# Two-layer hybrid block: modulated retention followed by gated linear recurrence

A Trainium2 kernel in Tile, and a series of changes to it. Each change is traced through the code, then its result is given.

The kernel projects tokens for a retention layer, runs the chunked retention forwards and backwards, and then runs a gated linear recurrence with its output projection. Operands are split into a rounded high part and a low remainder, and three matmuls per tile recover the precision. The `Seven` steps form each projection from seven block products: `prep` writes weight tiles into six `cb` slots, `room` counts the free ones, and `use` issues the matmuls. Between steps `mod_do` builds modulation vectors on the vector engine in `acc` tiles, `mod_sum` reduces them on the tensor engine into the single `md` bank, and `mod_cols_done` reads that bank some ticks later. The step loop runs under `tc.manual_schedule()`, so each queue follows the order of the code, while the framework adds the waits for data and for slots.

## The inputs

The reference program's inputs, by name, type and shape:

~~~text
x: float32 [1, 1024, 1024]
c: float32 [1, 1024]
ctx: float32 [1, 256, 1024]
c_ctx: float32 [1024]
mod_w: float32 [2, 1024, 3072]
mod_b: float32 [2, 3072]
norm_pre: float32 [2, 1024]
norm_post: float32 [2, 1024]
ret_w_in: float32 [1, 1024, 6144]
ret_log_decay: float32 [1, 2, 4]
ret_gn: float32 [1, 2048]
ret_w_out: float32 [1, 2048, 1024]
lru_w_in: float32 [1, 1024, 2560]
lru_conv_w: float32 [1, 4, 1280]
lru_conv_b: float32 [1, 1280]
lru_w_a: float32 [1, 2, 10, 128, 128]
lru_b_a: float32 [1, 2, 1280]
lru_w_x: float32 [1, 2, 10, 128, 128]
lru_b_x: float32 [1, 2, 1280]
lru_lambda: float32 [1, 2, 1280]
lru_w_out: float32 [1, 1280, 1024]
~~~

## The kernel

This version passes the check below. Parts that the changes do not touch are left out, as marked.

~~~python
from contextlib import ExitStack
import numpy as np
import concourse.bass as bass
import concourse.tile as tile
from concourse import mybir
from concourse._compat import with_exitstack
F = mybir.dt.float32
R = mybir.dt.float32r
BF = mybir.dt.bfloat16
AF = mybir.ActivationFunctionType
ALU = mybir.AluOpType
PSUM = bass.MemoryType.PSUM
DRAM = bass.MemoryType.DRAM
P = 128
D = 1024
KT = D // P
SEQ = 1024
CTX = 256
NTOK = SEQ + CTX
H = 4
DK = 256
DV = 512
C = 256
NB = 10
EPS = 1e-6
GAP = 4
XW = SEQ + GAP + CTX
NBIG = 10
WARM = 28
C_EYE = 0
C_ONE = C_EYE + P
C_RELF = C_ONE + P
C_RELB = C_RELF + 2 * C
C_EYE2 = C_RELB + 2 * C
C_POS = C_EYE2 + 2 * C
C_END = C_POS + 9
V_C = 0
V_NP = V_C + 2 * KT
V_SH = V_NP + 2 * KT
V_SC = V_SH + 2 * KT
V_GA = V_SC + 2 * KT
V_PO = V_GA + 2 * KT
V_GN = V_PO + 2 * KT
V_CW = V_GN + 16
V_CB = V_CW + 4 * NB
V_BA = V_CB + NB
V_BX = V_BA + 2 * NB
V_LAM = V_BX + 2 * NB
V_END = V_LAM + 2 * NB
@with_exitstack
def hybrid_kernel(ctx: ExitStack, tc: tile.TileContext, x, cx, cst, rope, par, ldec,
                  mod0, modw, wru, wro, wlx, wlg, wgt, wlo, out):
    nc = tc.nc
    V, A, G, T, S = nc.vector, nc.scalar, nc.gpsimd, nc.tensor, nc.sync
    def pool(name, stack=ctx, space=None, side="left"):
        kw = {"side": side} if space is None else {"space": space}
        return stack.enter_context(tc.tile_pool(name=name, bufs=1, reuse_waits="tile", **kw)
                                   if space is not DRAM else tc.tile_pool(name=name, bufs=1, **kw))
    def split_l(eng, lo, full, hi):
        eng.tensor_tensor(lo, full, hi.bitcast(F), ALU.subtract)
# ... lines 61 to 63 left out
    def big(shape, dt, name):
        return bigp.tile(shape, dt, tag="big", name=name, bufs=NBIG)
    dq = [[dp.tile([P, 2, C], F, name=f"dq{h}_{c}") for c in range(5)] for h in range(H)]
    dk = [[dp.tile([P, 2, C], F, name=f"dk{h}_{c}") for c in range(5)] for h in range(H)]
    dkt = [[dp.tile([P, 2, DK], F, name=f"dkt{h}_{c}") for c in range(5)] for h in range(H)]
    dv = [[dp.tile([P, 2, DV], F, name=f"dv{h}_{c}") for c in range(5)] for h in range(H)]
    dg = [[dp.tile([P, 4, C], F, name=f"dg{h}_{c}") for c in range(5)] for h in range(H)]
    dmask = [dp.tile([P, 2, C], F, name=f"dmask{h}") for h in range(H)]
    dgn = [dp.tile([1, D], F, name=f"dgn{i}") for i in range(3)]
    dx1 = [dp.tile([P, D], F, name=f"dx1{t}") for t in range(8)]
    dog = dp.tile([P, 8, NB - 2, P], F, name="dog")
    dy = [[dp.tile([P, 4, 512], F, name=f"dy{g}{a}") for a in range(2)] for g in range(2)]
    dh = [dp.tile([P, 4, 512], F, name=f"dh{i}") for i in range(2)]
    prm = per.tile([P, V_END], F, name="prm")
    S.dma_start(prm, par)
    cmisc = per.tile([P, 2 * P], F, name="cmisc")
# ... lines 80 to 82 left out
    decs = per.tile([P, H, 8], F, name="decs")
    cd = per.tile([P, H, 2], F, name="cd")
    spc = per.tile([P, 2, 2 * NB], F, name="spc")
    gcol = per.tile([P, 2, 2, 2, KT], F, name="gcol")
    gcols = per.tile([P, 2, KT], F, name="gcols")
    act = per.tile([P, KT, 2], F, name="act")
    A.activation(act, prm[:, V_C:V_C + 2 * KT].rearrange("p (k w) -> p k w", w=2), AF.Silu)
    def gm(layer, which, kind):
        return gcol[:, layer, which, kind, :]
    def rms_rstd(ss):
        V.tensor_scalar(ss, ss, 1.0 / D, EPS, ALU.mult, ALU.add)
        A.activation(ss, ss, AF.Sqrt)
        V.reciprocal(ss, ss)
    GN = (512, 512, 256)
    class Tokens:
        def __init__(self, name):
            self.t = {}
            self.name = name
# ... lines 101 to 107 left out
        def at(self, i, g, k, n=1):
            if g == 2:
                return self.t[g, i][:, k:k + n, :]
            return self.t[g, k // 4, i][:, k % 4:k % 4 + n, :]
        def seg(self, i, g, k, lo, n):
            return self.at(i, g, k)[:, 0, lo:lo + n]
# ... lines 114 to 116 left out
    def w1_load(h, u, raw=None, pair=None):
        if raw is None:
            raw = wp.tile([P, D], F, tag="raw", name="raw", bufs=2)
        S.dma_start(raw, wru[h, u])
        if pair is not None:
            return raw, pair[:, 0], pair[:, 1]
        both = wp.tile([P, 2, D], R, tag="tw", name="w", bufs=5)
        return raw, both[:, 0], both[:, 1]
# ... lines 125 to 135 left out
    def w1_unit(h, u):
        w = w1_load(h, u)
        w1_split(u, w)
        return w[1:]
    epa_st = ExitStack()
    cs = pool("cs", epa_st, side="right").tile([P, 2, SEQ], F, name="cs")
# ... lines 142 to 147 left out
    def pbank(name, bufs=6):
        return psa.tile([P, 512], F, tag="pp", name=name, bufs=bufs)
# ... lines 150 to 157 left out
    def squares(xts, junk, ss, js):
        for j in js:
            A.activation(junk(), xts[j], AF.Square, accum_out=ss[:, j:j + 1])
# ... lines 161 to 167 left out
    def transpose_k(ps, xts, k):
        for j, xt in enumerate(xts):
            T.transpose(ps[:, j * P:(j + 1) * P], xt[:, k * P:(k + 1) * P], ident)
# ... lines 171 to 188 left out
    def sp_x():
        return sp.tile([P, D], F, tag="xt", name="xt", bufs=4)
    def sp_y():
        return sp.tile([P, 512], F, tag="y", name="y", bufs=4)
    def sp_junk():
        return sp.tile([P, D], BF, tag="y", name="junk", bufs=4)
    rstd0 = per.tile([P, 10], F, name="rstd0")
    def load_mod(k):
        mw = sp.tile([P, KT, 2 * P], F, tag="mw", name="mw", bufs=3)
        S.dma_start(mw, mod0[k])
        return mw
    def mod_mul(acc, mw):
        for kt in range(KT):
            o, a = acc[:, kt % 2, :], act[:, kt, 0:1]
# ... lines 203 to 206 left out
        V.tensor_tensor(acc[:, 0, :], acc[:, 0, :], acc[:, 1, :], ALU.add)
    def mod_cols(ps, acc):
        for s_ in range(2):
            T.matmul(ps[:, 2 * s_:2 * s_ + 2], acc[:, 0, s_ * P:(s_ + 1) * P], ones[:, 0:2], start=True, stop=True)
    npg = per.tile([P, KT], F, name="npg")
    V.scalar_tensor_tensor(npg, prm[:, V_SC:V_SC + KT], 1.0, prm[:, V_NP:V_NP + KT], ALU.add, ALU.mult)
    def mod_done(k, sh, gn_):
        A.activation(gm(0, 0, 0)[:, k:k + 1], gn_, AF.Identity, bias=npg[:, k:k + 1], scale=prm[:, V_NP + k:V_NP + k + 1])
        A.activation(gm(0, 0, 1)[:, k:k + 1], sh, AF.Identity, bias=prm[:, V_SH + k:V_SH + k + 1])
# ... lines 216 to 220 left out
    def mod_step(k):
        accl[k] = sp_y().rearrange("p (a b) -> p a b", a=2)
        mod_mul(accl[k], mws.pop(k))
    def mod_close(k):
        ps = psa.tile([P, 512], F, tag=("kt", "md")[bool(k)], name="ps_c")
        mod_cols(ps, accl.pop(k))
        mod_done(k, ps[:, 0:1], ps[:, 2:3])
    def modulate0(k):
        t = xT[k // 4][:, k % 4, :]
        modulate(t, t, 0, k, A, V if k == 7 else G)
# ... lines 231 to 249 left out
    warm = psa.tile([P, 512], F, tag="md", name="warm")
    for i in range(WARM):
        if i == WARM // 2:
            ps0 = psa.tile([P, 512], F, tag="kt", name="ps_c")
# ... lines 254 to 258 left out
    def split_a(i, **kw):
        w1_split(UN0[i], unw[i], 0, 512, **kw)
    def split_b(i, **kw):
        w1_split(UN0[i], unw[i], 512, **kw)
# ... lines 263 to 331 left out
    def kdec(h, d, tt):
        return decs[:, h, 4 * d + tt:4 * d + tt + 1]
    def qdec(h, d, tt):
        return decs[:, h, 4 * d + 2 + tt:4 * d + 3 + tt]
# ... lines 336 to 343 left out
    def finish_g(pool_, h, u, g, ps, tag, bufs, put=S.dma_start):
        n = GN[g]
        sgu = pool_.tile([P, 512], F, tag=tag, name="sgu", bufs=bufs)
# ... lines 347 to 352 left out
    def g_unit(pool_, h, u, groups):
        w = w1_unit(h, 8 + u)
        for g in groups:
            g_piece(pool_, h, u, g, w, "sgu", 3)
    with ExitStack() as st:
        ep = None
        def mod_mul1(acc, mw, k, w):
            if k == 0:
                V.tensor_scalar(acc, mw, act[:, k, w:w + 1], None, ALU.mult)
            else:
                V.scalar_tensor_tensor(acc, mw, act[:, k, w:w + 1], acc, ALU.mult, ALU.add)
        def mod_vec(layer, kind, vecs):
            accs = [ep.tile([P, D], F, tag=f"acc{w}", name="acc") for w in vecs]
            for k in range(KT):
                mw = ep.tile([P, D], F, tag="mwl", name="mwl", bufs=2)
# ... lines 368 to 371 left out
        def mod_sum(layer, kind, vecs, accs, lo=0, n=D, then=None):
            m, k0 = n // P, lo // P
            ps = psa.tile([P, 512], F, tag="md", name="ps_m")
            ps = ps[:, 0:4 * m].rearrange("p (w b c) -> p w b c", w=2, c=2)
            for w, acc in enumerate(accs):
                for k in range(m):
                    T.matmul(ps[:, w, k], acc[:, k * P:(k + 1) * P], ones[:, 0:2], start=True, stop=True)
            if then:
                then(lambda: mod_cols_done(layer, kind, vecs, ps, m, k0))
            else:
                mod_cols_done(layer, kind, vecs, ps, m, k0)
# ... lines 383 to 394 left out
        def decays():
            ct = ep.tile([P, 3, 2 * C], F, name="ct")
            S.dma_start(ct, cst[:, C_RELF:C_POS].rearrange("p (a b) -> p a b", a=3))
            pos = ep.tile([P, 9], F, name="pos")
            S.dma_start(pos, cst[:, C_POS:C_END])
            lg = ep.tile([P, 2 * H], F, name="lg")
            S.dma_start(lg, ldec.partition_broadcast(P))
            V.scalar_tensor_tensor(lg, lg, -1.0, lg, ALU.mult, ALU.min)
            for h in range(H):
                lf, lb = lg[:, h:h + 1], lg[:, H + h:H + h + 1]
                m = ep.tile([P, 2 * C], F, tag="m", name="m", bufs=2)
# ... lines 406 to 414 left out
        def rates():
            sm_ = ep.tile([P, 4, 2 * NB], F, name="spl")
# ... lines 417 to 443 left out
        def finish_kq(h, g, kq, pse):
            n = GN[g]
            dst = dq[h] if kq else dk[h]
            o2 = epa.tile([P, 2, 512], F, tag="o2", name="o2", bufs=2)
# ... lines 448 to 453 left out
            for t in range(2):
                for eo in range(2):
                    r[t, eo] = epa.tile([P, 512], F, tag="rr", name="rr", bufs=4)
# ... lines 457 to 462 left out
        def k_tokens(h, g, o2):
            for j in range(GN[g] // C):
                ps = psa.tile([P, 2, DK], F, tag="kt", name="kt")
# ... lines 466 to 469 left out
                kt = epa.tile([P, 2, DK], F, tag="ktok", name="ktok", bufs=2)
                A.activation(kt, ps, AF.Copy)
                S.dma_start(dkt[h][0 if g == 2 else 1 + 2 * g + j], kt)
        def v_stage(h, chunks, between=None):
            un = [w1_unit(h, 4 + u) for u in range(4)]
            for c in chunks:
# ... lines 476 to 478 left out
                ev = ep.tile([P, 2, DV], F, tag="ev", name="ev", bufs=2)
# ... lines 480 to 510 left out
        def next_mod():
            mod_sum(0, 0, (1,), accs.pop())
            accs.append(mod_vec(0, 1, (1,)))
# ... lines 514 to 516 left out
        def ep_s(dt=F, n=512):
            return ep.tile([P, n], dt, tag="sgu", name="y", bufs=3)
        xt_ = wp.tile([P, 2, D], F, tag="tw", name="xt", bufs=5)
# ... lines 520 to 522 left out
        squares(xts, lambda: ep.tile([P, D], BF, tag="sgu", name="junk", bufs=3), rstd0[:, 8:10], range(2))
# ... lines 524 to 528 left out
        def rr(name="rr", dt=F):
            return ep.tile([P, 512], dt, tag="rr", name=name, bufs=8)
        def cb(shape, dt=R, name="cb"):
            return ep.tile(shape, dt, tag="cb", name=name, bufs=6)
        raws_ = [0]
        def raw_w(h, u):
            raws_[0] += 1
            if raws_[0] % 2:
                raw = wp.tile([P, D], F, tag="raw", name="raw", bufs=2)
            else:
                raw = ep.tile([P, D], F, tag="rw", name="raw", bufs=2)
            S.dma_start(raw, wru[h, u])
            return raw
        def store(n, dst, src):
            later(n, lambda: S.dma_start(dst, src))
        def unit_cb(h, u):
            raw, wh, wl = raw_w(h, u), cb([P, D]), cb([P, D])
            w1_split(u, (raw, wh, wl), on=(V, V, G)[u % 3])
            return wh, wl
        def keys(h, c, o):
            ps = pbank("kt").rearrange("p (a b) -> p a b", a=2)
            for tt in range(2):
                for e in range(2):
                    T.transpose(ps[:, tt, e * P:(e + 1) * P], o[e][:, tt * P:(tt + 1) * P], ident)
            kt = rr("ktok").rearrange("p (a b) -> p a b", a=2)
            A.activation(kt, ps, AF.Copy)
            store(1, dkt[h][c], kt)
        def ctx_unit(ps, w):
            for k in range(KT):
                for i, (w_, x_) in enumerate(((0, 0), (0, 1), (1, 0))):
                    T.matmul(ps, w[w_][:, k * P:(k + 1) * P], hT.at(x_, 2, k)[:, 0, :],
                             start=k == 0 and i == 0, stop=k == KT - 1 and i == 2)
        def ctx_done(h, kind, u, ps, scale=1.0):
            o = rr("ctx").rearrange("p (a b) -> p a b", a=2)
            if kind == "g":
                A.activation(o, ps, AF.Silu)
                store(1, dg[h][0][:, u:u + 2, :], o)
            else:
                A.activation(o, ps, AF.Copy, scale=scale)
                store(1, (dk if kind == "k" else dq)[h][0], o)
                if kind == "k":
                    later(4, lambda: keys(h, 0, (o[:, 0], o[:, 1])))
        waiting = []
        def later(n, fn):
            waiting.append([n, fn])
        def tick():
            for w in waiting:
                w[0] -= 1
            for w in [w for w in waiting if w[0] <= 0]:
                waiting.remove(w)
                w[1]()
        w = w1_unit(0, 11)
        g_piece(ep, 0, 3, 0, w, "rr", 8)
        hT.alloc(2)
        modulated(xts, 2, pbank, rr)
        g_piece(ep, 0, 3, 1, w, "rr", 8)
        for i in range(2):
            S.dma_start(dh[i], hT.t[1, 0, i].bitcast(F))
        prods = {"B11": [hT.t[0, 0, i] for i in range(2)], "B21": [hT.t[0, 1, i] for i in range(2)],
                 "B22": [hT.t[1, 1, i] for i in range(2)]}
        for nm in ("T2", "T1", "T3", "T4"):
            prods[nm] = [big([P, 4, 512], R, nm) if nm == "T4" else
                         ep.tile([P, 4, 512], R, name=nm) if nm == "T3" and i else
                         wp.tile([P, 4, 512], R, tag="tw", name=nm, bufs=5) for i in range(2)]
# ... lines 593 to 612 left out
        for u in range(4):
            wv = unit_cb(0, 4 + u)
            for j in range(2):
                for k in (2 * u, 2 * u + 1):
                    for i, (x_, w_) in enumerate(((0, 0), (0, 1), (1, 0))):
                        T.matmul(psv[j], hT.seg(x_, 2, k, j * P, P), wv[w_][:, (k % 2) * 512:(k % 2 + 1) * 512],
                                 start=k == 0 and i == 0, stop=k == KT - 1 and i == 2)
            tick()
        sums(2)
# ... lines 622 to 630 left out
            ctx_done(0, "g", u, ps)
            tick()
        class Seven:
            ORDER = ("A11", "A12", "S2", "S1", "S3", "S4", "A22", "A21")
            LO = {"A11": 1, "A12": 1, "S2": 1, "S1": 1, "S3": 1, "S4": 1, "A22": 1, "A21": 1}
            def __init__(self, h, kind, u):
                self.h, self.kind, self.u = h, kind, u
                self.v = kind == "v"
                self.slots = 2 if self.v else 1
                self.scale = DK ** -0.5 if kind == "k" else 1.0
                self.w, self.c, self.q, self.s2 = {}, {}, [], []
            def load(self, i):
                raw = raw_w(self.h, self.u + i)
                self.q += [raw] if self.v else [raw[:, j * 512:(j + 1) * 512] for j in range(2)]
            def prep(self, nm):
                on = (V, G)[self.LO[nm]]
                if self.v:
                    hi, lo = cb([P, D]), cb([P, D])
                else:
                    both = cb([P, 2, 512])
                    hi, lo = both[:, 0], both[:, 1]
                self.w[nm] = hi, lo
                for n in range(0, 512 * self.slots, 512):
                    a1, a2, b1, b2 = ([q[:, n:n + 512] for q in self.q] + [None] * 3)[:4]
                    src = {"A11": a1, "A12": a2, "A21": b1, "A22": b2}.get(nm)
                    if src is None:
                        if nm == "S4":
                            src = self.s2.pop(0)
                            V.tensor_tensor(src, a2, src, ALU.subtract)
                        else:
                            src = ep.tile([P, 512], F, tag="s", name="s", bufs=4)
                            if nm == "S3":
                                V.tensor_tensor(src, a1, b1, ALU.subtract)
                            else:
                                V.tensor_tensor(src, b1, b2, ALU.add)
                            if nm == "S2":
                                V.tensor_tensor(src, src, a1, ALU.subtract)
                                self.s2.append(src)
                    h_, l_ = hi[:, n:n + 512], lo[:, n:n + 512]
                    A.activation(h_, src, AF.Copy)
                    split_l(on, l_, src, h_)
            def banks(self, nm):
                return [pbank(nm) for _ in range(self.slots)]
            def mm(self, pss, nm, bt, first=True):
                w, x = self.w[nm], prods[bt]
                for b, ps in enumerate(pss):
                    for j in range(self.slots):
                        for k in range(4):
                            for i, (w_, x_) in enumerate(((0, 0), (0, 1), (1, 0))):
                                flags = dict(start=first and j == 0 and k == 0 and i == 0, stop=k == 3 and i == 2,
                                             skip_group_check=True)
                                if self.v:
                                    o = (2 * b + j) * P
                                    T.matmul(ps[:, j * C:(j + 1) * C], x[x_][:, k, o:o + P],
                                             w[w_][:, k * C:(k + 1) * C], **flags)
                                else:
                                    T.matmul(ps, w[w_][:, k * P:(k + 1) * P], x[x_][:, k, :], **flags)
            def ctx(self, e):
                ws = [self.w[nm] for nm in (("A11", "A12"), ("A21", "A22"))[e]]
                if self.v or e == 0:
                    self.px = pbank("ps_x").rearrange("p (a b) -> p a b", a=2)
                for j in range(self.slots):
                    for k in range(KT):
                        w, kk = ws[k // 4], k % 4
                        for i, (w_, x_) in enumerate(((0, 0), (0, 1), (1, 0))):
                            flags = dict(start=k == 0 and i == 0, stop=k == KT - 1 and i == 2)
                            if self.v:
                                T.matmul(self.px[:, j], hT.seg(x_, 2, k, j * P, P), w[w_][:, kk * C:(kk + 1) * C],
                                         **flags)
                            else:
                                T.matmul(self.px[:, e], w[w_][:, kk * P:(kk + 1) * P], hT.at(x_, 2, k)[:, 0, :],
                                         **flags)
                if self.v:
                    o = rr("ev").rearrange("p (a b) -> p a b", a=2)
                    A.activation(o, self.px, AF.Copy)
                    store(1, dv[self.h][0][:, :, e * C:(e + 1) * C], o)
                elif e:
                    ctx_done(self.h, self.kind, self.u - 8 if self.kind == "g" else self.u, self.px, self.scale)
            def keep(self, pss):
                out = []
                for ps in pss:
                    out.append(rr("keep"))
                    A.activation(out[-1], ps, AF.Copy, scale=self.scale)
                return out
            def plus(self, pss, kept):
                for ps, t in zip(pss, kept):
                    if self.scale == 1.0:
                        V.tensor_tensor(t, ps, t, ALU.add)
                    else:
                        V.scalar_tensor_tensor(t, ps, self.scale, t, ALU.mult, ALU.add)
                return kept
            def use(self, nm):
                if nm == "A11":
                    self.pa = self.banks("pa")
                    self.mm(self.pa, nm, "B11")
                    self.r1 = self.keep(self.pa)
                elif nm == "A12":
                    pb = self.banks("pb")
                    self.mm(pb, nm, "B21")
                    self.done(0, 0, self.plus(pb, self.r1))
                    self.ctx(0)
                elif nm == "S2":
                    self.mm(self.pa, nm, "T2", False)
                    self.u2 = self.keep(self.pa)
                elif nm == "S1":
                    self.pc = self.banks("pc")
                    self.mm(self.pc, nm, "T1")
                    self.r5 = self.keep(self.pc)
                elif nm == "S3":
                    self.mm(self.pa, nm, "T3", False)
                    self.done(1, 1, self.plus(self.pa, self.r5))
                elif nm == "S4":
                    self.mm(self.pc, nm, "B22", False)
                    self.done(0, 1, self.plus(self.pc, self.u2))
                elif nm == "A22":
                    self.mm(self.pa, nm, "T4", False)
                    self.done(1, 0, self.pa)
                else:
                    self.ctx(1)
            def done(self, i, g, ts):
                h, raw = self.h, (i, g) == (1, 0)
                if self.kind == "v":
                    for b, t in enumerate(ts):
                        if raw:
                            t, ps = rr("ev"), t
                            A.activation(t, ps, AF.Copy)
                        store(1, dv[h][1 + 2 * g + b][:, :, i * C:(i + 1) * C], t.rearrange("p (a b) -> p a b", a=2))
                elif self.kind == "g":
                    o = rr("sgu") if raw else ts[0]
                    A.activation(o, ts[0], AF.Silu)
                    for j in range(2):
                        store(1, dg[h][1 + 2 * g + j][:, self.u - 8 + i, :], o[:, j * C:(j + 1) * C])
                else:
                    self.c[i, g] = ts[0]
                    if (0, g) in self.c and (1, g) in self.c:
                        self.rotate(g, self.c[0, g], self.c[1, g])
            def rotate(self, g, ce, co):
# ... lines 768 to 781 left out
                if self.kind == "k":
                    for j in range(2):
                        later(5 + j, lambda j=j: keys(self.h, 1 + 2 * g + j, [o[:, j * C:(j + 1) * C] for o in (t0, ce)]))
        work = [Seven(h, kind, u) for h in range(1, H) for kind, u in
                (("k", 0), ("q", 2), ("v", 4), ("g", 8), ("g", 10))[:3 if h == H - 1 else 5]]
        steps = [(w, nm) for w in work for nm in Seven.ORDER]
        MP = 256
        mods = [(l, kind, vecs, lo, MP) for l, kind, vecs in ((0, 2, (0, 1)), (1, 0, (0, 1)), (1, 1, (0, 1)), (1, 2, (0,)))
                for lo in range(0, D, MP)]
        mod_steps = [(m, k) for m in mods for k in range(KT + 1)]
        mod_raw = {}
        accs = {}
        def mod_load(i):
            (l, kind, vecs, lo, n), k = mod_steps[i]
            if k < KT:
                mod_raw[i] = ep.tile([P, n], F, tag="mwl", name="mwl", bufs=3)
                A.dma_start(mod_raw[i], modw[l, k * P:(k + 1) * P, kind * D + lo:kind * D + lo + n])
        def mod_do(i):
            m, k = mod_steps[i]
            if k == KT:
                a_ = accs.pop(m)
                mod_sum(*m[:3], a_, *m[3:], lambda fn: later(2, fn))
                return
            if k == 0:
                accs[m] = [ep.tile([P, m[4]], F, tag=f"acc{w}", name="acc", bufs=1) for w in m[2]]
            mw = mod_raw.pop(i)
            for w, acc in zip(m[2], accs[m]):
                mod_mul1(acc, mw, k, w)
        mod_i = mod_at = 0
        MGAP = 1
        for i in range(3):
            mod_load(i)
        seven_order = ExitStack()
        seven_order.enter_context(tc.manual_schedule())
        made, room, raws_free = 0, 6, 4
        held = []
        loads = [(w, i) for w in work for i in range(4 if w.v else 2)]
        def load_raws():
            nonlocal raws_free
            while loads and raws_free:
                w, i = loads.pop(0)
                w.load(i)
                raws_free -= 1
        def preps():
            nonlocal made, room, raws_free
            while made < len(steps):
                nw, nn = steps[made]
                need = {"A11": 1, "A12": 2}.get(nn, 4) if nw.v else 4
                if nw.slots > room or len(nw.q) < need:
                    break
                nw.prep(nn)
                room -= nw.slots
                made += 1
                if nn == "A21":
                    raws_free += 4 if nw.v else 2
            load_raws()
        load_raws()
        preps()
        for si, (w, nm) in enumerate(steps):
            if made <= si:
                preps()
            w.use(nm)
            if si == len(steps) - 4:
                gate0 = w1_unit(3, 8)
            if si == len(steps) - 2:
                for i in range(2):
                    t = big([P, 4, 512], R, "hT10")
                    S.dma_start(t.bitcast(F), dh[i])
                    hT.t[1, 0, i] = t
                gate1 = w1_load(3, 9)
            held.append(w.slots)
            if nm not in ("A11", "A22"):
                room += sum(held)
                held = []
            preps()
            tick()
            for i in range({"v": 3, "g": 2}.get(w.kind, int(nm in ("A11", "A12", "S2", "S1", "A21")))):
                if mod_i < len(mod_steps):
                    if mod_steps[mod_i][1] == KT and si < mod_at + MGAP:
                        break
                    mod_at = si
                    mod_do(mod_i)
                    mod_i += 1
                    if mod_i + 2 < len(mod_steps):
                        mod_load(mod_i + 2)
            assert si + 1 < len(steps) or mod_i == len(mod_steps)
        while waiting:
            tick()
    epa_st.close()
    p3 = ExitStack()
    p2 = ExitStack()
    b2p = pool("big2", p3, side="right")
    ra = pool("retA", p2, side="right")
    def big2(shape, dt, name):
        return b2p.tile(shape, dt, tag="big2", name=name, bufs=2)
    def raw2(name, src):
        raw = ra.tile([P, 2, C], F, tag="raw2", name=name, bufs=3)
        S.dma_start(raw, src)
        return raw
    def raw4(name):
        return ra.tile([P, D], F, tag="raw4", name=name, bufs=2)
    def raw_v(h, c):
        raw = raw4("vraw").rearrange("p (a b) -> p a b", a=2)
        S.dma_start(raw, dv[h][c])
        return raw
    def load_v(h, c, raw=None, on=None):
        raw = raw_v(h, c) if raw is None else raw
        vh = ra.tile([P, 2, DV], R, tag="vh", name="vh", bufs=2)
        vl = ra.tile([P, 2, DV], R, tag="vl", name="vl", bufs=2)
        A.activation(vh, raw, AF.Copy)
        split_l(on or G, vl, raw, vh)
        return vh, vl
    def split_qk(pool_, raw, nm, bufs, on=None):
        qh = pool_.tile([P, 2, C], R, tag=nm + "h", name=nm + "h", bufs=bufs)
        ql = pool_.tile([P, 2, C], R, tag=nm + "l", name=nm + "l", bufs=bufs)
        A.activation(qh, raw, AF.Copy)
        split_l(on or G, ql, raw, qh)
        return qh, ql
    def load_q(h, c, raw=None, on=None):
        return split_qk(ra, raw2("qraw", dq[h][c]) if raw is None else raw, "q", 2, on)
    def load_kd(h, d, c, raw=None):
        if raw is None:
            raw = raw2("ktraw", dkt[h][c])
        kd = (ra if d else rc).tile([P, 2, 2, DK], R, tag="kd", name="kd")
# ... lines 906 to 923 left out
    def state_of(table, h):
        if h not in table:
            table[h] = {"t": big2([P, 2, DV], F, "stB") if table is stB else rc.tile([P, 2, DV], F, name="stF"),
                        "new": True}
        else:
            table[h]["new"] = False
        return table[h]
    def state_both(d):
        both = big2([P, 2, 2, DV], R, "sB") if d else first_sf.pop() if first_sf else new_sf()
        return both[:, 0], both[:, 1]
    def new_sf():
        return rc.tile([P, 2, 2, DV], R, name="sF")
# ... lines 936 to 949 left out
    BC = (0, 4, 3, 2, 1)
# ... lines 951 to 957 left out
    def back_step(bank, h, i):
        c = BC[i]
        if c:
            qq = bq.pop((h, i))
            for qt in range(2):
                ps = q_state(bank, qq, spB[h], qt)
                o = ra.tile([P, DV], F, tag="opart", name="opart", bufs=8)
# ... lines 965 to 973 left out
    def put_later(dst, src):
        puts.append((dst, src))
# ... lines 976 to 995 left out
    def fwd_load(h, c, raws=(None, None)):
# ... lines 997 to 999 left out
        if (h, c) == (0, 0):
            kk = ra.tile([P, 2, 2, C], R, tag="kd", name="kT")
        else:
            kk = rc.tile([P, 2, 2, C], R, name="kT")
# ... lines 1004 to 1011 left out
    def back_raws(h, i):
        c = BC[i]
        return (raw2("qraw", dq[h][c]) if c else None, raw2("ktraw", dkt[h][c]) if c != 1 else None,
                raw_v(h, c) if c != 1 else None)
# ... lines 1016 to 1041 left out
    def bank_m(name):
        return psm.tile([P, 512], F, tag="m", name=name, bufs=4)
    def bank_a(name):
        return psa2.tile([P, 512], F, tag="a", name=name, bufs=2)
    def bank_y(name):
        return psy.tile([P, 512], F, tag="y", name=name, bufs=2)
    yac, wo = {}, {}
    h2 = Tokens("h2")
    def raw_wo(h, k, raw=None):
        raw = raw4("woraw") if raw is None else raw
        S.dma_start(raw, wro[(4 * h + k) * P:(4 * h + k + 1) * P, :])
        return raw
    def load_wo(h, k, raw=None):
# ... lines 1055 to 1059 left out
        wo[h, k] = w
    def out_proj(s, qt, later=False):
        oh, ol = s.og[qt]
        t = 2 * s.c + qt
# ... lines 1064 to 1081 left out
    class Finish:
        def __init__(self, t):
            self.t = t
            self.y = yac[t // 2][:, t % 2, :]
            self.ss = rd.tile([P, 2], F, tag="ssl", name="ssl", bufs=6)
        def load(self):
            t = self.t
            self.xt = raw4("xt")
            S.dma_start(self.xt, cx[t * P:(t + 1) * P, :] if t < 2 else x[(t - 2) * P:(t - 1) * P, :])
        def load_gate(self):
            t = self.t
            if t in (0, 2):
                gn[0] = rd.tile([P, D], F, tag="gn", name="gn")
                S.dma_start(gn[0], dgn[0 if t else 1].rearrange("o d -> (o d)").partition_broadcast(P))
        def square(self, i):
            junk = rd.tile([P, D], BF, tag="t2", name="junk", bufs=4)
            A.activation(junk, self.y, AF.Square, accum_out=self.ss[:, i:i + 1])
# ... lines 1099 to 1107 left out
        def store(self):
            if self.t >= 2:
                G.dma_start(dx1[self.t - 2], self.y)
# ... lines 1111 to 1115 left out
    def convert(c, xn, ks=range(0, KT, 2), lo_on=(V, G), bank=bank_a, later=False):
# ... lines 1117 to 1121 left out
        for k in ks:
            ps = bank("xnT").rearrange("p (a b) -> p a b", a=2)
            y = rd.tile([P, 512], F, tag="t2", name="y", bufs=4).rearrange("p (a b) -> p a b", a=2)
# ... lines 1125 to 1144 left out
    def in_v(j):
        return ra.tile([P, D], F, tag=("vh", "vl")[j], name="xnl", bufs=2)
    def load_mask(h):
        m = rc.tile([P, 2 * C], F, tag="mask", name="mask")
        S.dma_start(m, dmask[h].rearrange("p a b -> p (a b)"))
        return m
    seq = [(h, c) for h in range(H) for c in range(5)]
    mask = load_mask(0)
    def scores(s, between=None):
# ... lines 1154 to 1161 left out
        sf = rd.tile([P, 2 * C], F, tag="t2", name="sf", bufs=4)
        sh = rc.tile([P, 2 * C], R, tag="sch", name="sch")
        sl = rc.tile([P, 2 * C], R, tag="scl", name="scl")
# ... lines 1165 to 1175 left out
    def load_sg(s):
        s.sg = rc.tile([P, 4, C], F, tag="sg", name="sg")
        S.dma_start(s.sg, dg[s.h][s.c])
    def within(s, qt):
# ... lines 1180 to 1189 left out
        else:
            op = rd.tile([P, DV], F, tag="t2", name="o0", bufs=4)
            V.tensor_copy(op, o)
        s.os.append(op)
    def stats(s, qt):
        if qt == 0:
            s.mv = rd.tile([P, 2, 2], F, tag="mv", name="mv", bufs=3)
        bs = rd.tile([P, 6], F, tag="bs", name="bs", bufs=3)
        V.bn_stats(bs, s.os[qt])
        V.bn_aggr(s.mv[:, qt], bs)
    def root(s):
        s.rs = rd.tile([P, 2, 2], F, tag="rs", name="rs", bufs=3)
        V.tensor_scalar(s.rs[:, :, 0], s.mv[:, :, 1], EPS, None, ALU.add)
        A.activation(s.rs[:, :, 0], s.rs[:, :, 0], AF.Sqrt)
# ... lines 1204 to 1209 left out
    def gated(s):
        s.og, ogs = [], []
        for qt in range(2):
# ... lines 1213 to 1215 left out
            og = rd.tile([P, 4, P], F, tag="t2", name="og", bufs=4)
            V.tensor_tensor(og, pt_, s.sg[:, :, qt * P:(qt + 1) * P], ALU.mult)
            oh = rd.tile([P, 4, P], R, tag="oh", name="oh", bufs=2)
            A.activation(oh, og, AF.Copy)
            ogs.append((oh, og))
        for oh, og in ogs:
            ol = rd.tile([P, 4, P], R, tag="ol", name="ol", bufs=2)
# ... lines 1223 to 1300 left out
    wraw = {0: raw_wo(h, 0, ra.tile([P, D], F, tag="kd", name="woraw"))}
# ... lines 1302 to 1304 left out
    def xn_pair():
        return [[ra.tile([P, D], F, tag="kd", name="xnl")],
                [ra.tile([P, DV], F, tag="opart", name="xnl", bufs=8) for _ in range(2)]]
    def xn_v():
        return [[in_v(j)] for j in range(2)]
    def fin(c, j):
        return fins.get((c, j))
    late = None
    for c in range(5):
# ... lines 1314 to 1321 left out
        def piece():
            if pieces:
                pieces.pop(0)()
# ... lines 1325 to 1368 left out
        if c == 0:
            load_wo(h, 0, wraw[0])
            wraw[3] = raw_wo(h, 3, ra.tile([P, D], F, tag="kd", name="woraw"))
# ... lines 1372 to 1427 left out
    def unit(src, tag, w=D, bufs=3, dst=None, on=G, raw=None):
        dst = dst or wp2
        if raw is None:
            raw = wraws.tile([P, w], F, tag="raw", name="raw", bufs=2)
            S.dma_start(raw, src)
        wh = dst.tile([P, w], R, tag=tag + "h", name="wh", bufs=bufs)
        wl = dst.tile([P, w], R, tag=tag + "l", name="wl", bufs=bufs)
        A.activation(wh, raw, AF.Copy)
        split_l(on, wl, raw, wh)
        return wh, wl
    wxs = {}
    GO = (0, 512, SEQ)
    XO = (2, 2 + 512, 2 + SEQ + GAP)
# ... lines 1441 to 1454 left out
    def w_raw(raw, src):
        S.dma_start(raw, src)
        return raw
    raws = [w_raw(ra.tile([P, D], F, tag="kd", name="wraw"), wlx[0]), w_raw(raw4("wraw"), wlx[1])]
# ... lines 1459 to 1487 left out
    def bank_g():
        return px.tile([P, 1536], F, tag="gt", name="gt", bufs=2)
# ... lines 1490 to 1517 left out
    def wt(nm):
        return lp.tile([P, NTOK], F, tag="wt", name=nm, bufs=10)
    def stage_x(b, done=(), both=None):
        xrp = xrps[b % 2]
        for g in (2, 0, 1):
            if g not in done:
                project_x(b, g)
        xc = wt("xc")
        def cw(j):
            return prm[:, V_CW + 4 * b + j:V_CW + 4 * b + j + 1]
# ... lines 1528 to 1533 left out
        xh, xl = both or [lp.tile([P, NTOK], R, tag=f"xc{i}", name=f"xc{i}") for i in "hl"]
        def split():
            A.activation(xh, xc, AF.Copy)
            split_l(V, xl, xc, xh)
# ... lines 1538 to 1541 left out
    def stage_g(b):
        w = unit(wlg[b], "wx") if b else wlg0
        gs = lp.tile([P, SEQ], F, tag="gs", name="gs", bufs=3)
        for g in range(2):
            ps = proj(w, g) if b or g else psg0[:, 0:512]
            o = gs[:, g * 512:(g + 1) * 512]
            A.activation(o, ps, AF.Sigmoid)
            V.tensor_tensor(o, ps, o, ALU.mult)
        return gs
    def gate(b, q, wg, xx, alloc=wt):
        pg = bank_g()
# ... lines 1553 to 1561 left out
    def decay(b, gates, allocs=(wt, wt), between=None):
        ats = []
        for d in range(2):
# ... lines 1565 to 1568 left out
            A.activation(r, r, AF.Tanh, scale=spc[:, 0, col:col + 1])
            ats.append(at)
            if d == 0 and between:
                between()
        return ats
    def weigh(d, ats, gates):
        r, qd = gates[2 * d], wt("qd")
        G.tensor_tensor(qd, ats[d], ats[d], ALU.mult)
        V.scalar_tensor_tensor(r, qd, 1.0, r, ALU.add, ALU.mult)
    def stage_r1(b, xc, xx):
        wg = wgs.pop(b)
        gates = [gate(b, q, wg, xx) for q in range(4)]
        ats = decay(b, gates)
# ... lines 1582 to 1584 left out
        return ats, gates
    def stage_r2(b, ats, gates, gs, on=G):
        for d in range(2):
            A.activation(gates[2 * d], gates[2 * d], AF.Sqrt)
        hs = []
        for d in range(2):
            at, qd, hh = ats[d], gates[2 * d], gates[2 * d + 1]
            V.tensor_tensor(qd, qd, hh, ALU.mult)
            def dr(a, lo, hi):
                return a[:, lo:hi][:, ::-1] if d else a[:, lo:hi]
            V.tensor_tensor_scan(dr(hh, SEQ, NTOK), dr(at, SEQ, NTOK), dr(qd, SEQ, NTOK), 0.0, ALU.mult, ALU.add)
            last = hh[:, SEQ:SEQ + 1] if d else hh[:, NTOK - 1:NTOK]
            V.tensor_tensor_scan(dr(hh, 0, SEQ), dr(at, 0, SEQ), dr(qd, 0, SEQ), last, ALU.mult, ALU.add)
            hs.append(hh)
        hsum = hs[0][:, 0:SEQ]
        V.tensor_tensor(hsum, hsum, hs[1][:, 0:SEQ], ALU.add)
        on.tensor_tensor(gs, gs, hsum, ALU.mult)
    def store_g(b, gs):
        G.dma_start(dog[:, :, b, :], gs.rearrange("p (t c) -> p t c", c=P))
    x_, r_, g_, wgs = {}, {}, {}, {}
    def load_wg(b, on=G):
        wgs[b] = unit(wgt[b], "wg", 4 * P, 1, lp, on)
    load_wg(0)
    for b in range(NB - 1):
        x_[b] = stage_x(b, (2, 0) if b < 2 else ())
        if b >= 2:
            stage_r2(b - 2, *r_.pop(b - 2), g_[b - 2])
            store_g(b - 2, g_.pop(b - 2))
        g_[b] = stage_g(b)
        if b:
            r_[b - 1] = stage_r1(b - 1, *x_.pop(b - 1))
            load_wg(b)
    wl_ = {}
    def raw_op():
        return op_.tile([P, D], F, tag="raw", name="raw", bufs=2)
    def load_wl(k, hi=A, lo=V, raw=None):
# ... lines 1621 to 1623 left out
        wl_[k] = w
        return lambda: split_wl(w, raw, hi, lo)
    def split_wl(w, raw, hi, lo):
        if hi is A:
# ... lines 1628 to 1632 left out
    def load_og(t, lo=V):
        n = NB - 2
        both = big2([P, 2, n, P], R, "ogA")
        og = op_.tile([P, n, P], F, tag="ograw", name="og")
        S.dma_start(og, dog[:, t])
        A.activation(both[:, 0], og, AF.Copy)
        split_l(lo, both[:, 1], og, both[:, 0])
        for k in range(n):
            ogs[t, k] = both[:, 0, k, :], both[:, 1, k, :]
    def split_g(b, gs):
        both = [op_.tile([P, SEQ], R, tag="og89", name="og89", bufs=4) for _ in range(2)]
        A.activation(both[0], gs, AF.Copy)
        split_l(V, both[1], gs, both[0])
        for t in range(8):
            ogs[t, b] = tuple(o[:, t * P:(t + 1) * P] for o in both)
    def mm4(py, t, k, ns=range(2)):
        for i, (o_, w_) in enumerate(((0, 0), (0, 1), (1, 0))):
            for n in ns:
                T.matmul(py[n], ogs[t, k][o_], wl_[k][:, w_, n * 512:(n + 1) * 512],
                         start=k == 0 and i == 0, stop=k == NB - 1 and i == 2)
    fp = None
    def finish(t, py, step=D):
        xr = fp.tile([P, D], F, tag="xr", name="xr", bufs=2)
        S.dma_start(xr, dx1[t])
        ss = fp.tile([P, 2], F, tag="ss", name="ss", bufs=2)
        z = fp.tile([P, D], F, tag="z", name="z", bufs=2)
        for n in range(2):
            junk = fp.tile([P, 512], BF, tag="junk", name="junk", bufs=2)
# ... lines 1661 to 1668 left out
    def bank_p():
        py = py4.tile([P, 2, 512], F, tag="py", name="py", bufs=3)
        return [py[:, n, :] for n in range(2)]
    xw9 = [big([P, NTOK + 4 * P], R, "xw9") for _ in range(2)]
    xc9, xx9, split9 = stage_x(NB - 1, (), [t[:, :NTOK] for t in xw9])
    stage_r2(NB - 3, *r_.pop(NB - 3), g_[NB - 3])
    store_g(NB - 3, g_.pop(NB - 3))
    gs9 = stage_g(NB - 1)
    tail = ExitStack()
    tail.enter_context(tc.manual_schedule())
    py_st = ExitStack()
    wg, (xc8, xx) = wgs.pop(NB - 2), x_.pop(NB - 2)
    raws = [big([P, 2, D], F, "raws") for _ in range(2)]
    wst_b = [load_wl(0, A, V, raws[0][:, 0])]
    raw9 = wraws.tile([P, 4 * P], F, tag="raw", name="raw", bufs=2)
# ... lines 1684 to 1698 left out
    def wt_big(nm):
        return big([P, NTOK], F, nm)
    def wt_op(nm):
        return op_.tile([P, NTOK], F, tag="og89", name=nm, bufs=4)
# ... lines 1703 to 1750 left out
    gn1 = fp.tile([P, D], F, name="gn1")
# ... lines 1752 to 1754 left out
    for t in range(4, 8):
# ... lines 1756 to 1761 left out
        finish(t, py, 512 if last else D)
    py_st.close()
    pa_st.close()
    p3.close()
def _tables():
    cst = np.zeros((P, C_END), np.float32)
# ... lines 1768 to 1786 left out
    col = np.tile(np.arange(grid_w, dtype=np.float32), SEQ // grid_w)
# ... lines 1788 to 1790 left out
def _cols(v):
    return np.asarray(v).reshape(-1, P).T
def kernel(**inputs):
    import concourse.bacc as bacc
    from concourse.bass_utils import run_bass_kernel_spmd as run
    a = {k: np.asarray(v) for k, v in inputs.items()}
# ... lines 1797 to 1823 left out
    arrays = {
        "x": a["x"][0], "ctx": a["ctx"][0], "cst": cst, "rope": rope, "par": par,
        "ldec": a["ret_log_decay"][0].reshape(-1), "mod0": mod0, "modw": a["mod_w"], "wru": wru, "wro": a["ret_w_out"][0],
        "wlx": wl[0], "wlg": wl[1], "wgt": wgt, "wlo": a["lru_w_out"][0],
    }
    nc = bacc.Bacc("TRN2", target_bir_lowering=False, num_devices=1)
    ins, args = {}, []
    for name, v in arrays.items():
        v = np.ascontiguousarray(v)
        ins[f"in_{name}"] = v
        args.append(nc.dram_tensor(f"in_{name}", v.shape, mybir.dt.from_np(v.dtype), kind="ExternalInput").ap())
    args.append(nc.dram_tensor("out_0", (1, SEQ, D), F, kind="ExternalOutput").ap())
# ... lines 1836 to 1840 left out
~~~

## The check

Each version is built for the chip and then run in the instruction-level simulator with its race detector on. The run must end, and the outputs must be finite and agree with the reference within bounds. A version can fail by a data race (a PSUM bank conflict among them), a semaphore race, a deadlock, NaN or inf, wrong values, a read of memory that it has not written, or a refusal by the build. The simulator fills memory that was never written with NaN and refuses most reads of bytes that still belong to an earlier tile. Tile gives a tile its slot at its first write; tiles of one tag take their slots in the order in which the code first writes them, while other ready work may be reordered; a deadlock over slots is found when the kernel is built.

## Change 1, to the kernel above

~~~diff
--- before.py
+++ after.py
@@ -631,12 +631,16 @@
             ctx_done(0, "g", u, ps)
             tick()
         class Seven:
-            ORDER = ("A11", "A12", "S2", "S1", "S3", "S4", "A22", "A21")
+            ORDER = ("A11", "S1", "A12", "S2", "S4", "S3", "A21", "A22")
+            ORDER_V = ("A11", "A12", "S2", "S1", "S3", "S4", "A22", "A21")
+            FREES = {"A12": 0, "A11": 0, "S4": 3, "A21": 0, "A22": 2}
+            FREES_V = {"A11": 0, "A12": 2, "A22": 0, "A21": 2}
             LO = {"A11": 1, "A12": 1, "S2": 1, "S1": 1, "S3": 1, "S4": 1, "A22": 1, "A21": 1}
             def __init__(self, h, kind, u):
                 self.h, self.kind, self.u = h, kind, u
                 self.v = kind == "v"
                 self.slots = 2 if self.v else 1
+                self.order = self.ORDER_V if self.v else self.ORDER
                 self.scale = DK ** -0.5 if kind == "k" else 1.0
                 self.w, self.c, self.q, self.s2 = {}, {}, [], []
             def load(self, i):
@@ -784,7 +788,7 @@
                         later(5 + j, lambda j=j: keys(self.h, 1 + 2 * g + j, [o[:, j * C:(j + 1) * C] for o in (t0, ce)]))
         work = [Seven(h, kind, u) for h in range(1, H) for kind, u in
                 (("k", 0), ("q", 2), ("v", 4), ("g", 8), ("g", 10))[:3 if h == H - 1 else 5]]
-        steps = [(w, nm) for w in work for nm in Seven.ORDER]
+        steps = [(w, nm) for w in work for nm in w.order]
         MP = 256
         mods = [(l, kind, vecs, lo, MP) for l, kind, vecs in ((0, 2, (0, 1)), (1, 0, (0, 1)), (1, 1, (0, 1)), (1, 2, (0,)))
                 for lo in range(0, D, MP)]
@@ -799,22 +803,22 @@
         def mod_do(i):
             m, k = mod_steps[i]
             if k == KT:
-                a_ = accs.pop(m)
-                mod_sum(*m[:3], a_, *m[3:], lambda fn: later(2, fn))
+                def close():
+                    mod_sum(*m[:3], accs.pop(m), *m[3:], lambda fn: later(2, fn))
+                later(MGAP, close)
                 return
             if k == 0:
-                accs[m] = [ep.tile([P, m[4]], F, tag=f"acc{w}", name="acc", bufs=1) for w in m[2]]
+                accs[m] = [ep.tile([P, m[4]], F, tag=f"acc{w}", name="acc", bufs=2) for w in m[2]]
             mw = mod_raw.pop(i)
             for w, acc in zip(m[2], accs[m]):
                 mod_mul1(acc, mw, k, w)
-        mod_i = mod_at = 0
-        MGAP = 1
+        mod_i = 0
+        MGAP = 4
         for i in range(3):
             mod_load(i)
         seven_order = ExitStack()
         seven_order.enter_context(tc.manual_schedule())
         made, room, raws_free = 0, 6, 4
-        held = []
         loads = [(w, i) for w in work for i in range(4 if w.v else 2)]
         def load_raws():
             nonlocal raws_free
@@ -832,13 +836,13 @@
                 nw.prep(nn)
                 room -= nw.slots
                 made += 1
-                if nn == "A21":
+                if nn == nw.order[-1]:
                     raws_free += 4 if nw.v else 2
             load_raws()
         load_raws()
         preps()
         for si, (w, nm) in enumerate(steps):
-            if made <= si:
+            if made <= si + (nm == "A21"):
                 preps()
             w.use(nm)
             if si == len(steps) - 4:
@@ -849,17 +853,11 @@
                     S.dma_start(t.bitcast(F), dh[i])
                     hT.t[1, 0, i] = t
                 gate1 = w1_load(3, 9)
-            held.append(w.slots)
-            if nm not in ("A11", "A22"):
-                room += sum(held)
-                held = []
+            room += w.slots * (w.FREES_V if w.v else w.FREES).get(nm, 1)
             preps()
             tick()
-            for i in range({"v": 3, "g": 2}.get(w.kind, int(nm in ("A11", "A12", "S2", "S1", "A21")))):
-                if mod_i < len(mod_steps):
-                    if mod_steps[mod_i][1] == KT and si < mod_at + MGAP:
-                        break
-                    mod_at = si
+            for i in range({"v": 3, "g": 2}.get(w.kind, int(nm not in ("S3", "S4", "A22")))):
+                if mod_i < len(mod_steps) and (mod_steps[mod_i][1] or len(accs) < 2):
                     mod_do(mod_i)
                     mod_i += 1
                     if mod_i + 2 < len(mod_steps):
@@ -1600,7 +1598,8 @@
         V.tensor_tensor(hsum, hsum, hs[1][:, 0:SEQ], ALU.add)
         on.tensor_tensor(gs, gs, hsum, ALU.mult)
     def store_g(b, gs):
-        G.dma_start(dog[:, :, b, :], gs.rearrange("p (t c) -> p t c", c=P))
+        for t in (0, 4):
+            G.dma_start(dog[:, t:t + 4, b, :], gs[:, t * P:(t + 4) * P].rearrange("p (t c) -> p t c", c=P))
     x_, r_, g_, wgs = {}, {}, {}, {}
     def load_wg(b, on=G):
         wgs[b] = unit(wgt[b], "wg", 4 * P, 1, lp, on)
@@ -1826,7 +1825,7 @@
         "ldec": a["ret_log_decay"][0].reshape(-1), "mod0": mod0, "modw": a["mod_w"], "wru": wru, "wro": a["ret_w_out"][0],
         "wlx": wl[0], "wlg": wl[1], "wgt": wgt, "wlo": a["lru_w_out"][0],
     }
-    nc = bacc.Bacc("TRN2", target_bir_lowering=False, num_devices=1)
+    nc = bacc.Bacc("TRN2", target_bir_lowering=False, num_devices=1, dynamic_dma_scratch_size=8192)
     ins, args = {}, []
     for name, v in arrays.items():
         v = np.ascontiguousarray(v)
~~~

The change reorders the non-v `Seven` steps, returns `cb` room by table, defers each `mod_sum` four ticks with `acc` double-buffered, splits `store_g` and sets a DMA scratch size. Two things are to be checked: whether `preps` makes A22 before `ctx(1)` and `room` returns `cb` slots only after their last reader, and whether every `acc` slot's reads are issued before its next first write.

`ctx(1)` runs in step A21 and reads `self.w["A21"]` and `self.w["A22"]`, while the new `ORDER` puts A22 last. A one-slot work starts with six tiles made, A11 to S3, and `room` 0. S1 returns 1 and `preps` makes A21; S2 returns 1 and A22 is made, three steps before `ctx(1)`. S4 returns 3, S3 1 and A22 2, which is six again. `ctx(0)` in step A12 is the last reader of A11 and A12, and these come back inside S4's 3; A21 and A22 come back after A22's own `mm`. For v, A12 and A21 return the tiles of their `ctx` call after it.

`close` pops `accs` as it issues the matmuls that read `acc`, and a k = 0 entry needs `len(accs) < 2`. A third set is therefore first written after the oldest slot's reads are in T's queue. KT entries lie nine apart, taken at most three per step, so closes are three ticks apart or more. `mod_cols_done` follows its `mod_sum` by two ticks and empties the `md` bank first.

Verdict: it passes the check.

Result: the version passed the check.

## Change 2, to the kernel above

~~~diff
--- before.py
+++ after.py
@@ -728,7 +728,8 @@
                     pb = self.banks("pb")
                     self.mm(pb, nm, "B21")
                     self.done(0, 0, self.plus(pb, self.r1))
-                    self.ctx(0)
+                    if self.v:
+                        self.ctx(0)
                 elif nm == "S2":
                     self.mm(self.pa, nm, "T2", False)
                     self.u2 = self.keep(self.pa)
@@ -736,6 +737,8 @@
                     self.pc = self.banks("pc")
                     self.mm(self.pc, nm, "T1")
                     self.r5 = self.keep(self.pc)
+                    if not self.v:
+                        self.ctx(0)
                 elif nm == "S3":
                     self.mm(self.pa, nm, "T3", False)
                     self.done(1, 1, self.plus(self.pa, self.r5))
@@ -800,15 +803,15 @@
             m, k = mod_steps[i]
             if k == KT:
                 a_ = accs.pop(m)
-                mod_sum(*m[:3], a_, *m[3:], lambda fn: later(2, fn))
+                later(MGAP, lambda: mod_sum(*m[:3], a_, *m[3:], lambda fn: later(2, fn)))
                 return
             if k == 0:
-                accs[m] = [ep.tile([P, m[4]], F, tag=f"acc{w}", name="acc", bufs=1) for w in m[2]]
+                accs[m] = [ep.tile([P, m[4]], F, tag=f"acc{w}", name="acc", bufs=2) for w in m[2]]
             mw = mod_raw.pop(i)
             for w, acc in zip(m[2], accs[m]):
                 mod_mul1(acc, mw, k, w)
-        mod_i = mod_at = 0
-        MGAP = 1
+        mod_i = 0
+        MGAP = 4
         for i in range(3):
             mod_load(i)
         seven_order = ExitStack()
@@ -850,16 +853,13 @@
                     hT.t[1, 0, i] = t
                 gate1 = w1_load(3, 9)
             held.append(w.slots)
-            if nm not in ("A11", "A22"):
+            if nm not in ("A11", "A22") and (w.v or nm not in ("A12", "S2")):
                 room += sum(held)
                 held = []
             preps()
             tick()
             for i in range({"v": 3, "g": 2}.get(w.kind, int(nm in ("A11", "A12", "S2", "S1", "A21")))):
                 if mod_i < len(mod_steps):
-                    if mod_steps[mod_i][1] == KT and si < mod_at + MGAP:
-                        break
-                    mod_at = si
                     mod_do(mod_i)
                     mod_i += 1
                     if mod_i + 2 < len(mod_steps):
@@ -1600,7 +1600,8 @@
         V.tensor_tensor(hsum, hsum, hs[1][:, 0:SEQ], ALU.add)
         on.tensor_tensor(gs, gs, hsum, ALU.mult)
     def store_g(b, gs):
-        G.dma_start(dog[:, :, b, :], gs.rearrange("p (t c) -> p t c", c=P))
+        for t in (0, 4):
+            G.dma_start(dog[:, t:t + 4, b, :], gs[:, t * P:(t + 4) * P].rearrange("p (t c) -> p t c", c=P))
     x_, r_, g_, wgs = {}, {}, {}, {}
     def load_wg(b, on=G):
         wgs[b] = unit(wgt[b], "wg", 4 * P, 1, lp, on)
@@ -1826,7 +1827,7 @@
         "ldec": a["ret_log_decay"][0].reshape(-1), "mod0": mod0, "modw": a["mod_w"], "wru": wru, "wro": a["ret_w_out"][0],
         "wlx": wl[0], "wlg": wl[1], "wgt": wgt, "wlo": a["lru_w_out"][0],
     }
-    nc = bacc.Bacc("TRN2", target_bir_lowering=False, num_devices=1)
+    nc = bacc.Bacc("TRN2", target_bir_lowering=False, num_devices=1, dynamic_dma_scratch_size=8192)
     ins, args = {}, []
     for name, v in arrays.items():
         v = np.ascontiguousarray(v)
~~~

The change moves non-v `ctx(0)` to step S1, holds `room` longer, defers each `mod_sum` four ticks with `acc` double-buffered, splits `store_g` and sets a DMA scratch size. Two things are to be checked: whether the A11 and A12 `cb` tiles stay held until `ctx(0)` has read them, and whether each deferred `mod_sum` is issued before its `acc` slots are first written again.

In a one-slot work the steps begin A11, A12, S2, S1, and `ctx(0)` now reads the A11 and A12 weights inside `use("S1")`. Six tiles, A11 to S4, are made before the work starts. `held` collects one entry in each of the first three steps and the new condition returns none of them. At S1 `room += sum(held)` returns 4, on a line after `w.use(nm)`, so after `ctx(0)`.

KT entries lie nine apart and a step takes at most three, so they are three steps apart or more. With mod n's KT at step s, its `mod_sum` runs in tick s + 4; mod n + 2, which reuses its `acc` slots, can start in step s + 3, so V may stand waiting for it. T still arrives: step s + 4's weights come from earlier `preps` calls. The `md` bank was filled for mod n - 1 by tick s + 1 and its `mod_cols_done` issued by tick s + 3, ahead of that step's mod loop and V's wait. `mod_sum` then reads `acc`, and V continues.

Verdict: it passes the check.

Result: the version passed the check.

## Change 3, on top of change 2

~~~diff
--- before.py
+++ after.py
@@ -803,15 +803,15 @@
             m, k = mod_steps[i]
             if k == KT:
                 a_ = accs.pop(m)
-                later(MGAP, lambda: mod_sum(*m[:3], a_, *m[3:], lambda fn: later(2, fn)))
+                mod_sum(*m[:3], a_, *m[3:], lambda fn: later(2, fn))
                 return
             if k == 0:
-                accs[m] = [ep.tile([P, m[4]], F, tag=f"acc{w}", name="acc", bufs=2) for w in m[2]]
+                accs[m] = [ep.tile([P, m[4]], F, tag=f"acc{w}", name="acc", bufs=1) for w in m[2]]
             mw = mod_raw.pop(i)
             for w, acc in zip(m[2], accs[m]):
                 mod_mul1(acc, mw, k, w)
-        mod_i = 0
-        MGAP = 4
+        mod_i = mod_at = 0
+        MGAP = 1
         for i in range(3):
             mod_load(i)
         seven_order = ExitStack()
@@ -859,7 +859,7 @@
             preps()
             tick()
             for i in range({"v": 3, "g": 2}.get(w.kind, int(nm in ("A11", "A12", "S2", "S1", "A21")))):
-                if mod_i < len(mod_steps):
+                if mod_i < len(mod_steps) and (mod_steps[mod_i][1] or len(accs) < 2):
                     mod_do(mod_i)
                     mod_i += 1
                     if mod_i + 2 < len(mod_steps):
~~~

The change issues `mod_sum` immediately again, returns `acc` to one buffer, and conditions `mod_do` on `len(accs) < 2` without restoring the earlier `mod_at` break. Two things are to be checked: whether vector writes and tensor reads of the single `acc` buffer wait on each other without a cycle, and whether `mod_cols_done` reads each `md` bank before the next `mod_sum` writes it.

With k == KT, `mod_do` now issues `mod_sum` on the spot, and its T matmuls read `acc`. The next k = 0 entry, whose `mod_mul1` first writes the single slot, comes later in `mod_steps`. V's write therefore waits for matmuls that stand earlier in the code, and those matmuls wait for V's eight `mod_mul1` writes to that tile, earlier still. Under `tc.manual_schedule()` both waits point backwards, so V and T cannot wait on each other in a circle. `accs.pop(m)` leaves `accs` empty at every k = 0, so `len(accs) < 2` never holds an entry back; the steps offer 66 + 66 + 34 = 166 turns for 144 entries, and the final assert holds.

`mod_sum` in the mod loop of step s registers `mod_cols_done` with `later(2, fn)`, which runs in tick s + 2. The next KT entry lies nine entries on, and a step takes at most three, so the next `mod_sum` comes in step s + 3 or later. The reader of the `md` bank is issued before the next writer, without the `mod_at` break.

Verdict: it passes the check.

Result: the version passed the check.

## Change 4, on top of change 3

~~~diff
--- before.py
+++ after.py
@@ -802,11 +802,12 @@
         def mod_do(i):
             m, k = mod_steps[i]
             if k == KT:
-                a_ = accs.pop(m)
-                mod_sum(*m[:3], a_, *m[3:], lambda fn: later(2, fn))
+                def close():
+                    mod_sum(*m[:3], accs.pop(m), *m[3:], lambda fn: later(2, fn))
+                later(MGAP, close)
                 return
             if k == 0:
-                accs[m] = [ep.tile([P, m[4]], F, tag=f"acc{w}", name="acc", bufs=1) for w in m[2]]
+                accs[m] = [ep.tile([P, m[4]], F, tag=f"acc{w}", name="acc", bufs=2) for w in m[2]]
             mw = mod_raw.pop(i)
             for w, acc in zip(m[2], accs[m]):
                 mod_mul1(acc, mw, k, w)
~~~

The change defers each `mod_sum` by `MGAP`, one tick, through `close`, which pops `accs` only when it runs, and gives `acc` two buffers. Two things are to be checked: whether the `len(accs) < 2` guard keeps a third `acc` set from being written before the first is read, and whether `mod_cols_done` reads each `md` bank before the next `close` refills it.

`later(MGAP, close)` with `MGAP` 1, called in the mod loop of step s, runs `close` in tick s + 1. Until then mod n stays in `accs`, so mod n + 1 may start in step s with `len(accs)` 1 and takes the second `acc` slot. Mod n + 1's own KT lies nine entries on, at most three per step, so in step s + 3 or later. Mod n + 2 starts only after that, when `close` has long popped mod n and issued the matmuls that read its slots. The third first write waits only for earlier instructions. Its second slots cost at most 2 × 4 KiB; the Trainium skill's page "SBUF — State Buffer" gives 16 KiB of descriptor scratch, and `dynamic_dma_scratch_size=8192` leaves 8 KiB of that for tiles.

`mod_sum` inside `close` calls `later(2, fn)` during tick s + 1, so `mod_cols_done` reads the `md` bank in tick s + 3. The next `close` comes in tick s + 4 or later. Each fill of the one bank follows the reader of the fill before it.

Verdict: it passes the check.

Result: the version passed the check.

## Change 5, on top of change 2

~~~diff
--- before.py
+++ after.py
@@ -811,7 +811,7 @@
             for w, acc in zip(m[2], accs[m]):
                 mod_mul1(acc, mw, k, w)
         mod_i = 0
-        MGAP = 4
+        MGAP = 5
         for i in range(3):
             mod_load(i)
         seven_order = ExitStack()
~~~

The change raises `MGAP` from 4 to 5, so each deferred `mod_sum` is issued one tick later. Two things are to be checked: whether `mod_cols_done` has read the `md` bank before the next deferred `mod_sum` writes it, and whether each `mod_sum` is issued before a later `mod_do` first writes the `acc` slots it reads.

For a KT entry at step s, `mod_sum` fills the only `md` slot in tick s + 5 and `mod_cols_done` reads it in tick s + 7. KT entries lie three steps apart or more, so in code order each read precedes the next fill.

For `acc`, head 1 takes 66 mod entries and head 2's k and q ten, so v steps 56 to 63 take three each from entry 76. Entries 80, 89 and 98 are the KTs of mods 8, 9 and 10, at steps 57, 60 and 63; entry 99, also in step 63, starts mod 11. Mods 9 and 10 hold both `acc0` slots, so V waits there for mod 9's `mod_sum`, tick 65. That fill needs the `md` slot of mod 8, filled in tick 62 and read in tick 64.

By the Trainium skill's page "PSUM — Partial Sum Buffer" only V or A can read it. V stands at mod 11's write; A stands at step 63's `mod_load`, because entries 99 to 101 hold all three `mwl` slots until V moves. The circle is closed.

Verdict: it deadlocks.

Result: the version deadlocked.

~~~text
DeadlockException: Deadlock detected!
Tile ps_m_4995 (needed by I-4996, InstMatmult from kernel.py::378) is waiting for a slot of tag 'md' of pool 'ps1' (bufs=1); all of that tag's slots are held by ps_m_4852.
Tile acc_4947 (needed by I-4949, InstTensorScalarPtr from kernel.py::361) is waiting for a slot of tag 'acc0' of pool 'evS' (bufs=2); all of that tag's slots are held by acc_4504, acc_4724.
Tile mwl_4951 (needed by I-4952, InstDMACopy from kernel.py::801) is waiting for a slot of tag 'mwl' (without tag= or offset=, a tile's tag is its name) of pool 'evS' (bufs=3); all of that tag's slots are held by mwl_4867, mwl_4943, mwl_4945.
If the tiles on a line above must be live at the same time, raise bufs= for their tag or give some of them another tag.
  line 1837, in kernel: with tile.TileContext(nc) as tc:
~~~
